# A change to a kernel

A Trainium2 kernel in Tile. Each change is traced through the code before it is run; then its result is given, and at the end why.

## The inputs

From the reference program:

~~~python
D_MODEL = 1024
BATCH = 1
SEQ = 128
DEPTH = 1
DEC_BATCH = 1
DEC_SEQ = 1024
PAST_LEN = 128
GRID_W = 64
MIX_WIDTH = D_MODEL
ATT_WIDTH = MIX_WIDTH // 2
SSM_WIDTH = MIX_WIDTH - ATT_WIDTH
HEAD_DIM = 64
N_ATT_HEADS = ATT_WIDTH // (2 * HEAD_DIM)
SSM_GROUP = 16
N_SSM_GROUPS = SSM_WIDTH // SSM_GROUP
SSM_STATE = 64
IN_WIDTH = 3 * ATT_WIDTH + SSM_WIDTH
D_FF = -(-8 * D_MODEL // (3 * 256)) * 256
N_MOD = 6
Q_BLOCK = 128
ROPE_BASE = 10000.0
NORM_EPS = 1e-6
kernel_name = "hybrid_diffattn_s5_prefix_dit_step"
~~~

The reference program's inputs, by name, type and shape:

~~~text
x_prompt: float32 [1, 128, 1024]
x_sample: float32 [1, 1024, 1024]
cache_k: float32 [1, 1, 128, 8, 64]
cache_v: float32 [1, 1, 128, 4, 128]
state_ssm_re: float32 [1, 1, 2, 32, 64]
state_ssm_im: float32 [1, 1, 2, 32, 64]
c: float32 [1, 1024]
c_ctx: float32 [1024]
w_mod: float32 [1, 1024, 6144]
b_mod: float32 [1, 6144]
norm_g: float32 [1, 4, 1024]
w_in: float32 [1, 1024, 2048]
lam_params: float32 [1, 4, 64]
subln_g: float32 [1, 128]
ssm_lambda_re: float32 [1, 2, 32, 64]
ssm_lambda_im: float32 [1, 2, 32, 64]
ssm_log_step: float32 [1, 2, 32]
ssm_b_re: float32 [1, 2, 32, 64, 16]
ssm_b_im: float32 [1, 2, 32, 64, 16]
ssm_c_re: float32 [1, 2, 32, 16, 64]
ssm_c_im: float32 [1, 2, 32, 16, 64]
ssm_d: float32 [1, 2, 512]
w_glu: float32 [1, 512, 512]
b_glu: float32 [1, 512]
w_o: float32 [1, 1024, 1024]
w_ffn_in: float32 [1, 1024, 5632]
w_ffn_out: float32 [1, 2816, 1024]
~~~

## The kernel

This version passes the check below. Parts that the changes do not touch are left out, as marked.

~~~python
import math
from contextlib import ExitStack
import numpy as np
import concourse.bass as bass
import concourse.tile as tile
from concourse import mybir
from concourse.masks import make_identity
from concourse._compat import with_exitstack
F32 = mybir.dt.float32
F32R = mybir.dt.float32r
BF16 = mybir.dt.bfloat16
I32 = mybir.dt.int32
AF = mybir.ActivationFunctionType
ALU = mybir.AluOpType
PSUM = bass.MemoryType.PSUM
DRAM = bass.MemoryType.DRAM
P = 128
D = 1024
KD = D // P
ATT = 512
NH = 4
HD = 64
NG = 32
GC = 16
NST = 64
DFF = 2816
NF = DFF // P
GRID_W = 64
L_CTX = 128
L_LAT = 1024
CH = 8
NCH = L_LAT // CH
NCC = L_CTX // CH
NS = NCH + NCC
NT = 9
NTOK = NT * P
NQ = NG // 4
NW = 256
EPS = 1e-6
# ... lines 40 to 45 stand in the diff
C1 = 6.28125
C2 = float(np.round((2.0 * math.pi - C1) * 2.0 ** 22) / 2.0 ** 22)
C3 = 2.0 * math.pi - C1 - C2
TWOPI = 6.283185
@with_exitstack
def tile_hybrid_step(
    ctx: ExitStack,
    tc: tile.TileContext,
    x_prompt, x_sample, cache_k, cache_v, state_re, state_im, c_lat, c_ctx,
    w_mod, b_mod, norm_g, w_in, lam_params, subln_g,
    lam_re, lam_im, log_step, b_re, b_im, c_re, c_im, d_skip,
    w_glu, b_glu, w_o, w_ffn_in, w_ffn_out, rope_cos, rope_sin,
    y_prompt, y_sample, new_k, new_v, new_re, new_im,
):
    nc = tc.nc
    V, A, G, PE, DMA = nc.vector, nc.scalar, nc.gpsimd, nc.tensor, nc.sync
    def pool(name, bufs=1, space=None, side=None):
        es = ExitStack()
        kw = dict(name=name, bufs=bufs, reuse_waits="tile")
        if space is not None:
            kw["space"] = space
        if side is not None:
            kw["side"] = side
        return es, es.enter_context(tc.tile_pool(**kw))
    xs_v = x_sample.rearrange("b (p j) d -> (b p) j d", j=CH)
    ys_v = y_sample.rearrange("b (p j) d -> (b p) j d", j=CH)
# ... lines 72 to 76 left out
    wfi = w_ffn_in[0].rearrange("(k p) n -> p k n", p=P)
    wfo = w_ffn_out[0].rearrange("(f p) n -> p f n", p=P)
    wgl = w_glu[0].rearrange("(k p) n -> p k n", p=P)
    def x_rows(t):
        return xs_v[:, t, :] if t < CH else xp_v
    def y_rows(t):
        return ys_v[:, t, :] if t < CH else yp_v
    _, dr = pool("scratch", space=DRAM)
    ctx.push(_)
    q_s = [dr.tile([P, ATT], F32, name=f"q_s{t}") for t in range(NT)]
    k_s = [dr.tile([P, ATT], F32, name=f"k_s{t}") for t in range(NT)]
    v_s = [dr.tile([P, ATT], F32, name=f"v_s{t}") for t in range(NT)]
    u_c = dr.tile([P, ATT], F32, name="u_c")
    y_c = dr.tile([P, ATT], F32, name="y_c")
    kk_s = [dr.tile([P, 15 * GC], F32, name=f"kk_s{i}") for i in range(NQ)]
    mat_s = [dr.tile([P, 2, 1088], F32, name=f"mat_s{i}") for i in range(NQ)]
# ... lines 93 to 98 stand in the diff
    ident = cst.tile([P, P], F32, name="ident")
    make_identity(nc, ident)
    identr = cst.tile([P, P], F32R, name="identr")
    A.copy(identr, ident)
    silc = cst.tile([P, KD, 32], F32, name="silc")
    gT = cst.tile([P, 4, KD], F32, name="gT")
    mods = {n: cst.tile([P, 2, KD], F32, name=n) for n in ("sh1", "sc1", "sh2", "sc2")}
    nlam = cst.tile([P, 1], F32, name="nlam")
    gsub = cst.tile([P, 1], F32, name="gsub")
    bglu = cst.tile([P, 4], F32, name="bglu")
    def rsqrt(pl, ss, n, scale, tag):
        v = pl.tile([P, n], F32, tag=tag + "v", name=tag + "v")
        V.tensor_scalar(v, ss, scale, EPS, ALU.mult, ALU.add)
        yi = pl.tile([P, n], I32, tag=tag + "i", name=tag + "i")
        V.tensor_single_scalar(yi, v.bitcast(I32), 1, op=ALU.logical_shift_right)
        V.tensor_scalar(yi, yi, -1, 0x5F3759DF, ALU.mult, ALU.add)
        cur = yi.bitcast(F32)
        y = pl.tile([P, n], F32, tag=tag + "y", name=tag + "y")
        f = pl.tile([P, n], F32, tag=tag + "f", name=tag + "f")
        for _ in range(3):
            V.tensor_mul(f, cur, cur)
            V.scalar_tensor_tensor(f, f, -0.5, v, ALU.mult, ALU.mult)
            V.scalar_tensor_tensor(y, f, 1.5, cur, ALU.add, ALU.mult)
            cur = y
        return y
    def exp_exact(pl, out, x, tag):
        sh = list(x.shape)
# ... lines 126 to 134 left out
        acc = pl.tile(sh, F32, tag=tag + "a", name=tag + "a")
        cs = [1.0 / math.factorial(i) for i in range(8)]
        V.tensor_scalar(acc, r, cs[7], None, ALU.mult)
        for i in range(6, 0, -1):
            V.scalar_tensor_tensor(acc, acc, cs[i], r, ALU.add, ALU.mult)
        V.scalar_tensor_tensor(out, acc, 1.0, e.bitcast(F32), ALU.add, ALU.mult)
    pst_es, pst = pool("pst", space=PSUM)
    ps1_es, ps1 = pool("ps1", space=PSUM)
    def ps_t(name):
        return pst.tile([P, 512], F32, tag="t", bufs=2, name=name)
    pu_es, su = pool("pu", side="left")
    pp_es, pp = pool("pp", side="left")
    pw1_es, pw1 = pool("pw1", side="left")
    p0s_es, p0s = pool("p0s", side="left")
    pb_es, pb = pool("pb", side="right")
    p0_es, p0 = pool("p0", side="right")
    p0c_es, p0c = pool("p0c", side="right")
    p0d_es, p0d = pool("p0d", side="right")
    man = tc.manual_schedule()
    man.__enter__()
    wm_raw = {}
    def load_wm(pl, c0, n, k, bufs, tag="wm"):
        w = pl.tile([P, n], F32, tag=tag, bufs=bufs, name=f"wm{c0}_{k}")
        DMA.dma_start(w, wmod[:, k, c0:c0 + n])
        wm_raw[c0, k] = w
    xt = {}
    def load_x(t):
        xt[t] = p0.tile([P, D], F32, tag=f"x{t}", name=f"x{t}")
        DMA.dma_start(xt[t], x_rows(t))
    G.memset(silc, 0.0)
    cc = p0s.tile([P, 2, KD], F32, name="cc")
    DMA.dma_start(cc[:, 0, :], c_lat.rearrange("b (p k) -> (b p) k", k=KD))
    DMA.dma_start(cc[:, 1, :], c_ctx.rearrange("(p k) -> p k", k=KD))
# ... lines 168 to 175 left out
    A.activation(silc[:, :, 0:2].rearrange("p k m -> p m k"), cc, AF.Silu)
# ... lines 177 to 198 left out
    def load_win(c0, kp):
        raw = pw1.tile([P, 2, NW], F32, tag="wraw", bufs=2, name="wraw")
        if c0 == GLU:
            DMA.dma_start(raw, wgl[:, kp % 2 * 2:kp % 2 * 2 + 2, kp // 2 * NW:(kp // 2 + 1) * NW])
        else:
            DMA.dma_start(raw, win[:, 2 * kp:2 * kp + 2, c0:c0 + NW])
        win_raw[c0, kp] = raw
    def split_win(c0, kp):
        raw = win_raw.pop((c0, kp))
        pl = p1c if (CHUNKS + [GLU]).index(c0) % 2 else pw1
        wh = pl.tile([P, 2, NW], F32R, tag="wh", bufs=4, name="wh")
        wl = pl.tile([P, 2, NW], F32R, tag="wl", bufs=4, name="wl")
        A.copy(wh, raw)
        V.tensor_sub(wl, raw, wh)
        win_w[c0, kp] = (wh, wl)
    CHUNKS = [1536, 1536 + NW, 1024, 1024 + NW, 512, 512 + NW, 0, NW]
    GLU = 2048
    WSEQ = [(c, kp) for c in CHUNKS + [GLU] for kp in range(4)]
    wpos = {"load": 0, "split": 0}
    later = []
    def win_load(n):
        for _ in range(n):
# ... lines 221 to 223 left out
    def win_split(n):
        for _ in range(n):
            if wpos["split"] < len(WSEQ):
                while wpos["load"] <= wpos["split"]:
# ... lines 228 to 230 left out
                later.append(lambda: win_load(max(0, wpos["split"] + 2 - wpos["load"])))
    wr0 = p0s.tile([P, 2048], F32, tag="wm", bufs=4, name="wr0")
    DMA.dma_start(wr0.rearrange("p (k n) -> p k n", k=KD), win[:, :, CHUNKS[0]:CHUNKS[0] + NW])
# ... lines 234 to 236 left out
    for t in range(4, NT):
        load_x(t)
    for r, src in enumerate((c_re, c_im)):
        DMA.dma_start(craw[:, :, r, :], src[0].rearrange("d g c p -> (d g) c p"))
    for r, src in enumerate((b_re, b_im)):
        DMA.dma_start(braw[:, r, :], src[0].rearrange("d g p c -> (d g) (p c)"))
# ... lines 243 to 251 left out
    th = p0s.tile([64, 2, NST], F32, name="th")
    V.tensor_scalar(th[:, 0, :], lim, step, None, ALU.mult)
    V.tensor_scalar(th[:, 1, :], th[:, 0, :], 8.0, None, ALU.mult)
    tn = p0s.tile([64, 2, NST], F32, name="tn")
    V.tensor_scalar(tn, th, INV2PI, MAGIC, ALU.mult, ALU.add)
    V.tensor_scalar(tn, tn, -MAGIC, None, ALU.add)
    for cv in (C1, C2):
        V.scalar_tensor_tensor(th, tn, -cv, th, ALU.mult, ALU.add)
    tl = p0s.tile([64, 2, NST], F32, name="tl")
    V.tensor_scalar(tl, tn, -C3, None, ALU.mult)
    tr = p0s.tile([64, 2, NST], F32, name="tr")
    V.tensor_add(tr, th, tl)
# ... lines 264 to 267 left out
    A.activation(cs, tr, AF.Sin, scale=0.5)
# ... lines 269 to 275 left out
    den, ta, tb, nr, tc_ = tt
    V.tensor_mul(den, lr, lr)
    V.tensor_mul(ta, lim, lim)
    V.tensor_add(den, den, ta)
    V.reciprocal(den, den)
    V.tensor_scalar(nr, qd[:, 0, :], -1.0, None, ALU.add)
    V.tensor_mul(ta, nr, lr)
    V.tensor_mul(tb, qd[:, 1, :], lim)
    V.tensor_add(ta, ta, tb)
    V.tensor_mul(qd[:, 2, :], ta, den)
    V.tensor_mul(ta, qd[:, 1, :], lr)
    V.tensor_mul(tb, nr, lim)
    V.tensor_sub(ta, ta, tb)
    V.tensor_mul(qd[:, 3, :], ta, den)
    r2, rl = th[:, 1, :], tl[:, 1, :]
    V.tensor_scalar(ta, r2, 12288.0, -12288.0, ALU.add, ALU.add)
    V.tensor_sub(tb, r2, ta)
    V.tensor_add(tb, tb, rl)
    V.tensor_scalar(tb, tb, INV2PI, None, ALU.mult)
    V.scalar_tensor_tensor(tb, ta, INV2PI - INVHI, tb, ALU.mult, ALU.add)
    V.tensor_scalar(ta, ta, INVHI, None, ALU.mult)
    V.tensor_add(tc_, ta, tb)
    V.tensor_scalar(qd[:, 7, :], tc_, 192.0, -192.0, ALU.add, ALU.add)
    V.tensor_sub(ta, ta, qd[:, 7, :])
    V.tensor_add(qd[:, 8, :], ta, tb)
# ... lines 301 to 306 left out
    lp = p0s.tile([P, 2, HD], F32, name="lp")
# ... lines 308 to 310 left out
    V.tensor_mul(lp, lamv[:, :, 0, :], lamv[:, :, 1, :])
    V.tensor_reduce(ls, lp, mybir.AxisListType.X, ALU.add)
# ... lines 313 to 319 left out
    for d, cols in enumerate(((0, NCH), (NCH - 1, NS - 1))):
# ... lines 321 to 327 left out
    def mod_mm(ps, c0, nq, k):
        for q in range(4):
            PE.matmul(ps[32 * q:32 * q + 32, :], silc[:, k, :],
# ... lines 331 to 346 left out
    for b0 in range(0, NQD, 8):
        nb = min(8, NQD - b0)
        pt = ps_t(f"pq{b0}")
# ... lines 350 to 356 left out
        for two in range(2):
            sl = slice(64 * two, 64 * two + 64)
            V.tensor_copy(prq[sl, b0 + s - 4:b0 + nb - 4, :],
                          pt[sl, s * 64:nb * 64].rearrange("p (n u t) -> p n u t", n=nb - s, t=2)[:, :, :, two])
    pt = ps_t("pgb")
# ... lines 362 to 366 left out
    pt = ps_t("ph0")
# ... lines 368 to 373 left out
    TG = [(0, 4), (4, 8), (8, 9)]
# ... lines 375 to 378 left out
        A.activation(jx, xt[t], AF.Square, accum_out=ss[:, t:t + 1])
# ... lines 380 to 392 left out
    for lo, n in ((1, 1), (2, 2), (4, 4)):
        yr = pw[:, 0, lo, :][:, None, :].to_broadcast([P, n, 64])
        yi = pw[:, 1, lo, :][:, None, :].to_broadcast([P, n, 64])
        xr, xi = pw[:, 0, 1:1 + n, :], pw[:, 1, 1:1 + n, :]
# ... lines 397 to 422 left out
    def h_mm(gi, k, pt):
        t0, t1 = TG[gi]
# ... lines 425 to 434 left out
            h0p[k] = ps1.tile([P, 512], F32, tag="mm", bufs=3, name="pt")
# ... lines 436 to 459 left out
    hh, hl, ht = {}, {}, {}
    def h_alloc(pl, gi):
        t0, t1 = TG[gi]
        n = (t1 - t0) * P
        ht[gi] = [[pl.tile([P, n], F32R, name=f"{s}{gi}_{k}") for k in range(KD)] for s in ("hh", "hl")]
# ... lines 465 to 467 left out
    def h_part(gi, k, eng):
        t0, t1 = TG[gi]
# ... lines 470 to 477 left out
        hf = p0.tile([P, 512], F32, tag="hf", bufs=3, name="hf")[:, :n]
# ... lines 479 to 503 left out
        pt = ps_t(f"pb{hf_}")
# ... lines 505 to 511 left out
    def bc_c(hf_):
# ... lines 513 to 516 left out
        for d in range(2):
            def src(sl):
                return pc[sl].rearrange("p (c d q g) -> p d q g c", d=2, q=NQ, g=4)[:, d]
            def dst(i, sl):
# ... lines 521 to 524 left out
    def bc_a(r):
        for d in range(2):
            src = pw[:, r].rearrange("p m (q d g) -> p d q g m", d=2, g=4)[:, d]
            if d:
                src = src[:, :, :, ::-1]
            A.copy(apw[:, r, :, 4 * d:4 * d + 4, :], src)
    mt = [p0c.tile([P, GC, NQ, 4], F32, name=f"mt{i}") for i in range(2)]
    def bc_m(d, E):
        fr = dq(fre)[:, d][:, None].to_broadcast([P, GC, NQ, 4])
# ... lines 534 to 547 left out
    def build(pb2, Q, d, st):
        def prod(dst, i1, i2, m0, nm):
            s = slice(4 * d, 4 * d + 4)
            v = [prm[:, Q, i, s, None, :].to_broadcast([P, 4, nm, GC]) for i in (i1, i2)]
            a = [apw[:, r, Q, s, m0:m0 + nm][:, :, :, None].to_broadcast([P, 4, nm, GC]) for r in (0, 1)]
            tmp = pb2.tile([P, 4, 9, GC], F32, tag="btmp", bufs=2, name="btmp")
            G.tensor_tensor(tmp[:, :, 0:nm], v[0], a[0], ALU.mult)
            V.tensor_mul(dst, v[1], a[1])
            V.tensor_add(dst, dst, tmp[:, :, 0:nm])
# ... lines 557 to 561 left out
        st[d] = (o, sm)
    def build_pe(pb2, Q, d, st):
        o, sm = st[d]
        pt = ps_t("psm")
# ... lines 566 to 589 left out
    def build_steps(pb2):
        st = [{} for _ in range(NQ)]
# ... lines 592 to 601 left out
    def win_mm(c0, t):
        ps = ps1.tile([P, 512], F32, tag="mm", bufs=3, name="ps_in")[:, 0:NW]
        (a, off), (b, _) = hh[t], hl[t]
        for k in range(KD):
            w = win_w[c0, k // 2]
            wh, wl = w[0][:, k % 2, :], w[1][:, k % 2, :]
# ... lines 608 to 612 left out
    def win_evac(c0, t, ps):
        if c0 >= 1536:
# ... lines 615 to 619 left out
            else:
                st = p1c.tile([P, NW], F32, tag="st", bufs=3, name="st")
# ... lines 622 to 624 left out
        st = p1c.tile([P, NW], F32, tag="st", bufs=3, name="st")
# ... lines 626 to 628 left out
        else:
# ... lines 630 to 635 left out
            s5 = st.rearrange("p (h a b e) -> p b h a e", a=2, b=2, e=16)
            r5 = rope["rs"][:, t, :].rearrange("p (a e) -> p a e", a=2)[:, None].to_broadcast([P, nh, 2, 16])
# ... lines 638 to 640 left out
        dst = (q_s, k_s, v_s)[sec][t]
        on_act = sec == 2 or t == CH
        def store():
            q = A if on_act else DMA
            q.dma_start(dst[:, cq:cq + NW], st)
            if t == CH and sec:
                o = (None, new_k, new_v)[sec].rearrange("a b t h e -> (a b t) (h e)")
                q.dma_start(o[:, cq:cq + NW], st)
# ... lines 649 to 652 left out
    def ssm_pipe(sp, Q):
# ... lines 654 to 661 left out
        A.activation(f2, f0, AF.Identity, bias=magic)
# ... lines 663 to 669 left out
        A.activation(f2, f0, AF.Identity, bias=magic)
# ... lines 671 to 675 left out
        o, gi = Q // 2, (Q % 2) * 4
# ... lines 677 to 683 left out
        r0 = 32 * o
# ... lines 685 to 706 left out
        def tmp(n):
            return sp.tile([P, 2, 2, NS], F32, tag=n, bufs=2, name=n)
# ... lines 709 to 811 left out
        pt = ps_t("pf")
# ... lines 813 to 816 left out
        for r, dst in enumerate((new_re, new_im)):
            DMA.dma_start(dst[0, 0].rearrange("d g p -> (d g) p"), f3[:, 64 * r:64 * r + 64])
        pt = ps_t("pyc")
# ... lines 820 to 844 left out
    def mod_steps(pl):
# ... lines 846 to 855 left out
        for n, (s, k) in enumerate(mseq):
# ... lines 857 to 859 left out
            if k == 0:
                ps = ps1.tile([P, 512], F32, tag="pmod", bufs=1, name="pmod")[:, 0:NW]
# ... lines 862 to 870 left out
            if k == KD - 1:
# ... lines 872 to 876 left out
                if s in (0, 3):
                    def gates(s=s, br=br, rows=rows):
                        V.tensor_add(rows, rows, br[:, 0])
                        V.tensor_mul(rows, rows, br[:, 1])
                        def store():
                            for q in range(4):
                                DMA.dma_start(gate_s[s // 3][:, q * NW:(q + 1) * NW], rows[32 * q:32 * q + 2, :])
# ... lines 884 to 898 left out
    def kv_steps(ktp):
        kins = {}
        def load(t):
            kin = ktp.tile([P, 2 * NH, HD], F32, tag="kin", bufs=2, name="kin")
            src = cache_k.rearrange("a b t h e -> (a b t) h e") if t < 0 else \
# ... lines 904 to 922 left out
        for n, t in enumerate(seq):
            split(n + 1)
            ks = kss.pop(n)
            for h2 in range(2):
# ... lines 927 to 930 left out
                dst = kvd["c"][:, h2 * 4:h2 * 4 + 4, :] if t == CH else \
# ... lines 932 to 948 left out
    def glu_mm(pl, c):
        zh, zl = zsp.pop(c)
        n = min(KC, L_LAT - c * KC)
        for m in range(4):
            ps = ps1.tile([P, 512], F32, tag="mm", bufs=3, name="pg")
            for k in range(4):
                wh, wl = win_w[GLU, m // 2 * 2 + k // 2]
# ... lines 956 to 1065 left out
    side = front_side()
    STEPS = [(c0, t) for c0 in CHUNKS for t in range(NT)]
    EVERY = 3
    for s, (c0, t) in enumerate(STEPS):
# ... lines 1070 to 1077 left out
        mm = win_mm(c0, t)
        part = True
        for n in range(KD // 2):
            ps = [next(mm) for _ in range(2)][0]
# ... lines 1082 to 1089 left out
    for _ in side:
# ... lines 1091 to 1094 left out
    def rsqrt_pool(pl, ss, n, scale, tag, bufs=1, split=False):
# ... lines 1096 to 1112 left out
    order = [CH] + list(range(CH))
# ... lines 1114 to 1118 left out
    def q_split(t, late=False):
        qin = tl_[t]["qin"]
        qh, ql = [pa.tile([P, 2 * NH, 2, HD], F32R, tag=n, bufs=1, name=n) for n in ("qh", "ql")]
        A.activation(qh[:, :, 0, :], qin, AF.Copy, scale=0.125)
# ... lines 1123 to 1126 left out
    def q_low(t):
        d = tl_[t]
        V.scalar_tensor_tensor(d["ql"][:, :, 0, :], d["qin"], 0.125, d["qh"][:, :, 0, :], ALU.mult, ALU.subtract)
        for x in (d["qh"], d["ql"]):
            G.tensor_scalar(x[:, :, 1, :], x[:, :, 0, :], 1.0, 0.0, ALU.mult, ALU.add)
    def q_trans(t, h):
        pt = ps_t("pq").bitcast(F32R)
        for m in range(2):
            for i, s in enumerate((tl_[t]["qh"], tl_[t]["ql"])):
                PE.transpose(pt[:, (2 * m + i) * P:(2 * m + i + 1) * P],
                             s[:, 2 * h + m].rearrange("p a e -> p (a e)"), identr)
        A.copy(tl_[t]["qT"][:, 2 * h:2 * h + 2].rearrange("p h a n -> p (h a n)"), pt)
    units = [(t, h) for t in order for h in range(NH)]
    us = {}
    def dims(t):
        return (NT, 3, KC, kvd["l"]) if t < CH else (1, 1, P, kvd["c"])
    def qk(i, m):
        t, h = units[i]
        nk, nc3, cw, K = dims(t)
        if m == 0:
            us[i] = dict(mx=pa.tile([P, 2], F32, tag="mx", bufs=4, name="mx"),
# ... lines 1148 to 1155 left out
        u["S"].append(S)
        V.tensor_reduce(u["mx"][:, m:m + 1], S[:, 0:nc3, 0:cw], mybir.AxisListType.XY, ALU.max, negate=True)
    def ex_(i, m):
# ... lines 1159 to 1162 left out
        A.activation(p[:, 0:nc3 * cw].rearrange("p (c n) -> p c n", n=cw), u["S"][m][:, 0:nc3, 0:cw], AF.Exp,
                     bias=u["mx"][:, m:m + 1], scale=1.0, accum_out=u["sm"][:, m:m + 1])
        u["p"].append(p)
# ... lines 1166 to 1174 left out
    def wtr(i, b0):
# ... lines 1176 to 1180 left out
        wT = u.setdefault("wT", {})[b0 // 3] = pa.tile([P, 3, P], F32, tag=f"wT{b0}", bufs=1, name="wT")
        b1 = min(nk, b0 + 3)
        pt = ps_t("pw")
        for b in range(b0, b1):
            PE.transpose(pt[:, (b - b0) * P:(b - b0 + 1) * P], u["p"][0][:, b * P:(b + 1) * P], ident)
        A.copy(wT[:, 0:b1 - b0, :].rearrange("p b n -> p (b n)"), pt[:, 0:(b1 - b0) * P])
    def pv(i):
        t, h = units[i]
        nk = dims(t)[0]
        u = us.pop(i)
        vv = vt if t < CH else vc[:, None, :]
        po = ps_t("po")[:, 0:P]
# ... lines 1193 to 1202 left out
    def o_red(t):
        d = tl_[t]
        V.tensor_reduce(d["ssq"], d["sq"], mybir.AxisListType.X, ALU.add)
        d["ro"] = rsqrt_pool(pa, d["ssq"], NH, 1.0 / P, "ro", split=True)
# ... lines 1207 to 1210 left out
    def o_store(t):
        d = tl_.pop(t)
        pt = ps_t("pot")
        for h in range(NH):
            PE.transpose(pt[:, h * P:(h + 1) * P], d["osb"][:, h, :], ident)
        oT = pa.tile([P, NH, P], F32, tag="oT", bufs=2, name="oT")
        A.activation(oT.rearrange("p h n -> p (h n)"), pt, AF.Identity, scale=gsub)
        DMA.dma_start(o_s[t], oT)
    wor = {}
    def wo_load(k):
        wor[k] = pmh.tile([P, KD, P], F32, tag="mx", bufs=2, name="wor")
        DMA.dma_start(wor[k].rearrange("p k n -> p (k n)"), wo[:, k, :])
    def wo_split(k, hf_):
        sl = slice(hf_ * 512, hf_ * 512 + 512)
        raw = wor[k].rearrange("p k n -> p (k n)")
        A.copy(woh[k][:, sl], raw[:, sl])
        G.tensor_tensor(wol[k][:, sl], raw[:, sl], woh[k][:, sl], ALU.subtract)
        if hf_ and k + 2 < KD:
            wo_load(k + 2)
    ts_ = {}
    def mx_load(t):
        mx_ = pmh.tile([P, KD, P], F32, tag="mx", bufs=2, name="mxt")
        DMA.dma_start(mx_[:, 0:4, :], o_s[t])
        DMA.dma_start(mx_[:, 4:8, :], z2_s[t // 3][:, :, (t % 3) * P:(t % 3 + 1) * P])
        ts_[t] = dict(mx=mx_)
    def mx_split(t):
        mx_ = ts_[t]["mx"]
        mh = pmh.tile([P, KD, P], F32R, tag="mh", bufs=2, name="mh")
        ml = pmh.tile([P, KD, P], F32R, tag="ml", bufs=2, name="ml")
        A.copy(mh[:, 0:4], mx_[:, 0:4])
        A.activation(mh[:, 4:8], mx_[:, 4:8], AF.Copy, scale=0.5)
        V.tensor_sub(ml[:, 0:4], mx_[:, 0:4], mh[:, 0:4])
        V.scalar_tensor_tensor(ml[:, 4:8], mx_[:, 4:8], 0.5, mh[:, 4:8], ALU.mult, ALU.subtract)
        ts_[t].update(mh=mh, ml=ml)
    def wo_mm(t):
        ps = psw.tile([P, 2, 512], F32, tag="mm", bufs=3, name="pso")
        mh, ml = ts_[t]["mh"], ts_[t]["ml"]
        for k in range(KD):
            for i, (l, r) in enumerate(((mh, woh), (mh, wol), (ml, woh))):
                for hf_ in range(2):
                    PE.matmul(ps[:, hf_, :], l[:, k, :], r[k][:, hf_ * 512:(hf_ + 1) * 512],
                              start=(k == 0 and i == 0), stop=(k == KD - 1 and i == 2))
            yield
        ts_[t]["ps"] = ps.rearrange("p a n -> p (a n)")
    gl_es, gl = pool("gl", side="left")
    z_split(gl, 1)
    gms = glu_mm(gl, 0)
    next(gms)
    z_split(gl, 2)
    for _ in gms:
        pass
    tm_es.close()
    vp_es, vp = pool("vp", side="right")
    vt = vp.tile([P, NT, ATT], F32, name="vt")
    vc = vp.tile([P, ATT], F32, name="vc")
    pa_es, pa = pool("pa", side="right")
    for t in (CH, 0):
        q_load(t)
    DMA.dma_start(vc, v_s[CH])
    DMA.dma_start(vt[:, 0, :], cache_v.rearrange("a b t h e -> (a b t) (h e)"))
    for t in range(CH):
        DMA.dma_start(vt[:, 1 + t, :], v_s[t])
    for _ in glu_mm(gl, 1):
        pass
    q_split(CH)
    for _ in glu_mm(gl, 2):
        pass
    gl_es.close()
    pw1_es.close()
    pp_es.close()
    pu_es.close()
    ps1_es.close()
    pw_es, pwo = pool("pwo", side="left")
    woh = [pwo.tile([P, D], F32R, name=f"woh{k}") for k in range(KD)]
    wol = [pwo.tile([P, D], F32R, name=f"wol{k}") for k in range(KD)]
    pmh_es, pmh = pool("pmh", side="left")
    psa_es, psa = pool("psa", space=PSUM)
    for h in range(NH):
        q_trans(order[0], h)
    q_split(order[1])
# ... lines 1291 to 1294 left out
    for i in range(-2, N):
# ... lines 1296 to 1310 left out
        if i == N - 6:
            mx_load(order[0])
        if i == N - 3:
            mx_split(order[0])
        if i == N - 2:
            psa_es.close()
            psw_es, psw = pool("psw", space=PSUM)
            first = wo_mm(order[0])
        if i >= N - 2:
            for _ in range(3):
                next(first, None)
        if i >= 0:
            pv(i)
        if j < N:
            t, h = units[j]
            tj = order.index(t)
            if tj + 1 < NT:
                q_trans(order[tj + 1], h)
            if h == NH - 1 and tj + 2 < NT:
                q_split(order[tj + 2], True)
            qk(j, 1)
            if h == NH - 1 and tj + 2 < NT:
                q_low(order[tj + 2])
# ... lines 1334 to 1336 left out
        if i >= 0:
            h = i % NH
            if h == NH - 1:
                o_sq(order[ti])
            if ti > 0:
                tp = order[ti - 1]
# ... lines 1343 to 1348 left out
            if h == 0 and ti + 2 < NT:
                q_load(order[ti + 2])
    for _ in first:
        pass
    mx_load(order[1])
    mx_split(order[1])
    mx_load(order[2])
    tp = order[-1]
    o_red(tp)
    o_norm(tp)
    second = wo_mm(order[1])
    for _ in range(4):
        next(second)
    o_store(tp)
    for _ in second:
        pass
    mx_split(order[2])
    mx_load(order[3])
# ... lines 1367 to 1377 stand in the diff
            g = pl.tile([P, D], F32, tag=tags[m], bufs=1, name=f"gg{i}{m}")
# ... lines 1379 to 1589 stand in the diff
        'ssm_c_re', 'ssm_c_im', 'ssm_d', 'w_glu', 'b_glu', 'w_o', 'w_ffn_in', 'w_ffn_out']
_OUTS = [((1, L_CTX, D), 'float32'), ((1, L_LAT, D), 'float32'),
         ((1, 1, L_CTX, 2 * NH, HD), 'float32'), ((1, 1, L_CTX, NH, 2 * HD), 'float32'),
         ((1, 1, 2, NG, NST), 'float32'), ((1, 1, 2, NG, NST), 'float32')]
def _rope_tables():
    tok = (np.arange(P)[:, None] * CH + np.arange(CH)[None, :])
    half = HD // 2
    inv = (np.float32(10000.0) ** (-np.arange(0, half, 2, dtype=np.float32) / np.float32(half))).astype(np.float32)
    ar = (tok // GRID_W).astype(np.float32)[..., None] * inv
    ac = (tok % GRID_W).astype(np.float32)[..., None] * inv
    cos = np.concatenate([np.cos(ar), np.cos(ar), np.cos(ac), np.cos(ac)], -1).astype(np.float32)
    sin = np.concatenate([np.sin(ar), np.sin(ac)], -1).astype(np.float32)
    return cos, sin
def kernel(**inputs):
    import concourse.bacc as _bacc
    import concourse.tile as _tile
# ... lines 1606 to 1610 left out
    named += list(zip(("rope_cos", "rope_sin"), _rope_tables()))
    for name, value in named:
        a = np.ascontiguousarray(value)
        arrays[f"in_{name}_dram"] = a
        args.append(nc.dram_tensor(f"in_{name}_dram", a.shape, _mybir.dt.from_np(a.dtype), kind="ExternalInput").ap())
    for i, (shape, dtype) in enumerate(_OUTS):
        dt = _mybir.dt.from_np(np.dtype(dtype))
        args.append(nc.dram_tensor(f"out_{i}_dram", shape, dt, kind="ExternalOutput").ap())
# ... lines 1619 to 1622 left out
~~~

## The check

Each version is built for the chip and then run in the instruction-level simulator with its race detector on. The run must end, and the outputs must be finite and agree with the reference within bounds. A version can fail by a data race, a semaphore race, a deadlock, NaN or inf, wrong values, a read of memory that it has not written, or a refusal by the build. The simulator fills memory that was never written with NaN and refuses most reads of bytes that still belong to an earlier tile. Tile gives a tile its slot at its first write; tiles of one tag take their slots in the order in which the code first writes them, while other ready work may be reordered; a deadlock over slots is found when the kernel is built.

## Change 1, to the kernel above

~~~diff
--- before.py
+++ after.py
@@ -40,6 +40,7 @@
 LAM_INIT = 0.8 - 0.6
 NKEY = NTOK
 KC = 384
+NB = 288
 MAGIC = 12582912.0
 INV2PI = 1.0 / (2.0 * math.pi)
 INVHI = 2608.0 / 16384.0
@@ -93,6 +94,7 @@
     z2_s = [dr.tile([P, 4, KC], F32, name=f"z2_s{i}") for i in range(3)]
     o_s = [dr.tile([P, 4, P], F32, name=f"o_s{t}") for t in range(NT)]
     x1_s = [dr.tile([P, D], F32, name=f"x1_s{t}") for t in range(NT)]
+    g_s = [dr.tile([P, NTOK], F32, name=f"g_s{f}") for f in range(NF)]
     gate_s = [dr.tile([2, D], F32, name=f"gate_s{i}") for i in range(2)]
     _, cst = pool("const")
     ctx.push(_)
@@ -1367,11 +1369,30 @@
     pa_es.close()
     vp_es.close()
     kvd["es"].close()
-    h2_es, h2p = pool("h2p", side="right")
-    h2h = [h2p.tile([P, KD, KC], F32R, name=f"h2h{c}") for c in range(3)]
-    h2l = [h2p.tile([P, KD, KC], F32R, name=f"h2l{c}") for c in range(3)]
-    pf0_es, pf0 = pool("pf0", side="right")
-    pm_es, pmx = pool("pmx", side="left")
+    rp_es, rp = pool("rp", side="right")
+    w0_es, w0 = pool("w0", side="right")
+    pm_es, pmx = pool("pmx", side="right")
+    slots = {"r": rp}
+    def slot(tag, shape=(P, 4, NB), dt=F32R):
+        return slots[tag[0]].tile(list(shape), dt, tag=tag, bufs=1, name=tag)
+    quart = [{n: slot(f"r{4 * b + i}", dt=F32) for i, n in enumerate(("A11", "A12", "A21", "A22"))} for b in range(2)]
+    aop = {}
+    def a_split(n, b, src, th, tl, eng=None):
+        h, l = slot(th), slot(tl)
+        A.copy(h, src)
+        (eng or V).tensor_tensor(l, src, h, ALU.subtract)
+        aop[n, b] = (h, l)
+    def a_sum(b, which, eng):
+        q = quart[b]
+        if which == "S1":
+            eng.tensor_tensor(q["A22"], q["A21"], q["A22"], ALU.add)
+        elif which == "S3":
+            eng.tensor_tensor(q["A21"], q["A11"], q["A21"], ALU.subtract)
+        elif which == "S2":
+            eng.tensor_tensor(q["A11"], q["A22"], q["A11"], ALU.subtract)
+        else:
+            eng.tensor_tensor(q["A12"], q["A12"], q["A11"], ALU.subtract)
+    WHERE = {"S1": "A22", "S3": "A21", "S2": "A11", "S4": "A12"}
     def gate_rows(pl, i, tags):
         out = []
         for m in range(2):
@@ -1379,211 +1400,366 @@
             DMA.dma_start(g, gate_s[i][m:m + 1, :].to_broadcast([P, D]))
             out.append(g)
         return out
-    def xr_load(t):
+    def xr_load(n):
         xr = pmx.tile([P, D], F32, tag="xr", bufs=1, name="xr")
-        DMA.dma_start(xr, x_rows(t))
-        ts_[t]["xr"] = xr
-    def post_ab(ta, tb):
-        st = pmx.tile([P, 2], F32, tag="st", bufs=2, name="st")
-        if tb is None or ta is None:
-            V.memset(st, 1.0)
-        if ta is not None:
-            a = ts_[ta]
-            a["x1"] = pmx.tile([P, D], F32, tag="x1", bufs=3, name="x1")
-            A.activation(a["x1"], a["ps"], AF.Square, accum_out=st[:, 0:1])
-        if tb is not None:
-            b = ts_[tb]
-            jk = b["ps"] if ta is not None else pmx.tile([P, D], F32, tag="xr", bufs=1, name="jk")
-            A.activation(jk, b["x1"], AF.Square, accum_out=st[:, 1:2])
-        r = rsqrt(pmx, st, 2, 1.0 / D, "ra")
-        if tb is not None:
-            G.tensor_scalar(b["x1"], b["x1"], r[:, 1:2], 0.0, ALU.mult, ALU.add)
-        if ta is not None:
-            V.scalar_tensor_tensor(a["x1"], a["ps"], r[:, 0:1], gg1[0 if ta < CH else 1], ALU.mult, ALU.mult)
-            V.tensor_add(a["x1"], a["x1"], a["xr"])
-            DMA.dma_start(x1_s[ta], a["x1"])
-    def post_c(t):
-        d = ts_.pop(t)
-        mi = 0 if t < CH else 1
-        hf = pmx.tile([P, KD, P], F32, tag="hf", bufs=1, name="hf")
+        DMA.dma_start(xr, x_rows(order[n]))
+        ts_[order[n]]["xr"] = xr
+    def post_a(n):
+        t = order[n]
+        d = ts_[t]
+        st = pmx.tile([P, 1], F32, tag="st", bufs=2, name="st")
+        d["x1"] = pmx.tile([P, D], F32, tag="x1", bufs=2, name="x1")
+        A.activation(d["x1"], d["ps"], AF.Square, accum_out=st)
+        r = rsqrt(pmx, st, 1, 1.0 / D, "ra")
+        V.scalar_tensor_tensor(d["x1"], d["ps"], r, gg1[0 if t < CH else 1], ALU.mult, ALU.mult)
+        V.tensor_add(d["x1"], d["x1"], d["xr"])
+    def post_b(n):
+        d = ts_[order[n]]
+        st = pmx.tile([P, 1], F32, tag="st", bufs=2, name="st")
+        d["xn"] = pmx.tile([P, D], F32, tag="xn", bufs=1, name="xn")
+        A.activation(d["xn"], d["x1"], AF.Square, accum_out=st)
+        DMA.dma_start(x1_s[order[n]], d["x1"])
+        r = rsqrt(pmx, st, 1, 1.0 / D, "ra")
+        V.tensor_scalar(d["xn"], d["x1"], r, None, ALU.mult)
+    def post_c(n):
+        d = ts_.pop(order[n])
+        mi = 0 if order[n] < CH else 1
         for h in range(2):
             pt = ps_t("pt2")
             for j in range(4):
                 k = 4 * h + j
-                PE.transpose(pt[:, j * P:(j + 1) * P], d["x1"][:, k * P:(k + 1) * P], ident)
+                PE.transpose(pt[:, j * P:(j + 1) * P], d["xn"][:, k * P:(k + 1) * P], ident)
             for j in range(4):
                 k = 4 * h + j
-                A.activation(hf[:, k, :], pt[:, j * P:(j + 1) * P], AF.Identity,
-                             bias=mods["sh2"][:, mi, k:k + 1], scale=mods["sc2"][:, mi, k:k + 1])
-        sl = slice(t % 3 * P, t % 3 * P + P)
-        A.copy(h2h[t // 3][:, :, sl], hf)
-        V.tensor_sub(h2l[t // 3][:, :, sl], hf, h2h[t // 3][:, :, sl])
-    gg1 = gate_rows(pmx, 0, ("gg", "hf"))
-    xr_load(order[0])
-    fw = {}
-    def f_load(f, i):
-        d = fw.setdefault(f, {})
-        d["raw", i] = (pf if f and i else pf0).tile([P, KD, P], F32, tag="raw", bufs=1, name="raw")
-        DMA.dma_start(d["raw", i], wfi[:, :, i * DFF + f * P:i * DFF + (f + 1) * P])
-    def f_split(f, i):
-        d = fw[f]
-        if i == 0:
-            pl = pf0 if f % 2 == 0 else pf
-            d["wh"] = pl.tile([P, 2, KD, P], F32R, tag="fwh", bufs=1, name="fwh")
-            d["wl"] = pl.tile([P, 2, KD, P], F32R, tag="fwl", bufs=1, name="fwl")
-        A.copy(d["wh"][:, i], d["raw", i])
-        V.tensor_sub(d["wl"][:, i], d["raw", i], d["wh"][:, i])
-    post_ab(order[0], None)
-    for n in range(2, NT + 1):
+                c = n * P
+                while c < (n + 1) * P:
+                    e = min((n + 1) * P, (c // NB + 1) * NB)
+                    q = c // NB
+                    dst = quart[q % 2]["A%d%d" % (1 + q // 2, 1 + h)]
+                    A.activation(dst[:, j, c - q * NB:e - q * NB], pt[:, j * P + c - n * P:j * P + e - n * P],
+                                 AF.Identity, bias=mods["sh2"][:, mi, k:k + 1], scale=mods["sc2"][:, mi, k:k + 1])
+                    c = e
+    gg1 = gate_rows(pmx, 0, ("gg", "xn"))
+    xr_load(0)
+    raw, wop = {}, {}
+    wlp = {}
+    wring = [("w0", i) for i in range(6)]
+    wpool = {"w0": w0}
+    def w_load(f):
+        if f >= NF:
+            return
+        for i, kh in ((0, 0), (1, 0), (1, 1), (0, 1)):
+            raw[f, i, kh] = wpool["w0" if f % 2 == 0 else "wl"].tile([P, 4, P], F32, tag=f"raw{f % 2}{i}{kh}", bufs=1,
+                                                                    name="raw")
+            DMA.dma_start(raw[f, i, kh], wfi[:, 4 * kh:4 * kh + 4, i * DFF + f * P:i * DFF + (f + 1) * P])
+    def w_split(f, n, src):
+        pl, i = wring.pop(0)
+        wring.append((pl, i))
+        h, l = [wpool[pl].tile([P, 4, P], F32R, tag=f"w{x}{i}", bufs=1, name=f"w{x}") for x in "hl"]
+        A.copy(h, src)
+        V.tensor_sub(l, src, h)
+        wop[f, n] = (h, l)
+    def w_step(f, s):
+        if f >= NF:
+            return
+        r11, r12, r21, r22 = raw[f, 0, 0], raw[f, 1, 0], raw[f, 0, 1], raw[f, 1, 1]
+        if s == 0:
+            w_split(f, 1, r11)
+        elif s == 1:
+            V.tensor_sub(r11, r12, r11)
+            t2 = wlp["t2"] = w0.tile([P, 4, P], F32, tag="t2", bufs=1, name="t2")
+            V.tensor_sub(t2, r22, r11)
+            w_split(f, 6, t2)
+        elif s == 2:
+            w_split(f, 5, r11)
+        elif s == 3:
+            V.tensor_sub(r12, r22, r12)
+            w_split(f, 7, r12)
+        elif s == 4:
+            w_split(f, 2, r21)
+        elif s == 5:
+            w_split(f, 3, r22)
+        else:
+            V.tensor_sub(r21, r21, wlp["t2"])
+            w_split(f, 4, r21)
+    for n in range(2, NT):
         if n + 2 < NT:
             mx_load(order[n + 2])
-        xr_load(order[n - 1])
-        if n in (4, 6):
-            f_load(0, n // 2 - 2)
-        post_ab(order[n - 1], order[n - 2])
-        if n - 3 >= 0:
-            post_c(order[n - 3])
-        if n < NT:
-            for _ in wo_mm(order[n]):
-                pass
+        if n == 2:
+            post_a(0)
+            post_b(0)
+            xr_load(1)
+            post_c(0)
+        post_a(n - 1)
+        xr_load(n)
+        post_b(n - 1)
         if n + 1 < NT:
             mx_split(order[n + 1])
-        if n in (5, 7):
-            f_split(0, n // 2 - 2)
+        if n == 4:
+            a_split("A11", 0, quart[0]["A11"], "r8", "r9")
+        if n == 5:
+            a_split("A12", 0, quart[0]["A12"], "r10", "r11")
+        if n == 3:
+            w_load(0)
+        if n in (4, 5, 6):
+            for s in (0, 1, 2, 3, 4, 6)[2 * n - 8:2 * n - 6]:
+                w_step(0, s)
+        mm = wo_mm(order[n])
+        for _ in range(6):
+            next(mm)
+        post_c(n - 1)
+        for _ in mm:
+            pass
+        if n == NT - 1:
+            a_split("A22", 0, quart[0]["A22"], "r12", "r13")
+            for s in ("S1", "S3", "S2", "S4"):
+                a_sum(0, s, G)
+    post_a(NT - 1)
+    pmh_es.close()
+    pw_es.close()
     psw_es.close()
     psf_es, psf_ = pool("psf", space=PSUM)
-    def f_mm(f, c, i, tag=None):
-        d = fw[f]
-        ps = psf_.tile([P, 2, 512], F32, tag="o", bufs=2, name="fg")[:, 0, :KC] if tag == "o" else (psf_.tile([P, 512], F32, tag="g", bufs=2, name="fg") if i == 0 or tag == "g" else ps_t("fu"))[:, :KC]
-        for k in range(KD):
-            PE.matmul(ps, d["wh"][:, i, k, :], h2h[c][:, k, :], start=(k == 0), stop=False)
-            PE.matmul(ps, d["wh"][:, i, k, :], h2l[c][:, k, :], start=False, stop=False)
-            PE.matmul(ps, d["wl"][:, i, k, :], h2h[c][:, k, :], start=False, stop=(k == KD - 1))
-        return ps
-    pg = {(0, 0): f_mm(0, 0, 0), (0, 1): f_mm(0, 0, 1, "g")}
-    post_ab(None, order[-1])
-    post_c(order[-2])
-    pg[1, 0] = f_mm(0, 1, 0, "o")
-    post_c(order[-1])
+    lp_es, lp = pool("lp", side="left")
+    wl_es, wl = pool("wl", side="left")
+    slots["l"] = lp
+    wpool["wl"] = wl
+    wring.insert(0, ("wl", 6))
+    w_load(1)
+    MUL = {1: ("A11", 1), 2: ("A12", 2), 3: ("S4", 3), 4: ("A22", 4), 5: ("S1", 5), 6: ("S2", 6), 7: ("S3", 7)}
+    tmp_pool = {}
+    later = []
+    def tmp(n, b):
+        return tmp_pool[b].tile([P, NB], F32, tag=f"{n}{b}", bufs=1, name=n)
+    def g_store(f, b, h, g):
+        later.append(lambda: DMA.dma_start(g_s[f][:, (2 * h + b) * NB:(2 * h + b + 1) * NB], g))
+    un = {}
+    def prod(f, i, b):
+        u = un.setdefault((f, b), {})
+        ps = u[i] = psf_.tile([P, 512], F32, tag="m", bufs=6, name=f"m{i}")[:, 0:NB]
+        (ah, al), (wh, wl_) = aop[MUL[i][0], b], wop[f, i]
+        for k in range(4):
+            for j, (w, a) in enumerate(((wh, ah), (wh, al), (wl_, ah))):
+                PE.matmul(ps, w[:, k, :], a[:, k, :], start=(k == 0 and j == 0), stop=(k == 3 and j == 2))
+        def ready(n, *need, into=None):
+            if n not in u and all(x in u for x in need):
+                u[n] = u[into] if into else tmp(n, b)
+                return True
+        if ready("s1", 1):
+            A.copy(u["s1"], u[1])
+        if ready("u2", 6, "s1"):
+            V.tensor_add(u["u2"], u[6], u["s1"])
+        if ready("u4", 5, "u2"):
+            V.tensor_add(u["u4"], u[5], u["u2"])
+        if ready("u3", 7, "u2"):
+            V.tensor_add(u["u3"], u[7], u["u2"])
+        if ready("c", 5, "u3", "u4", into="u2"):
+            V.tensor_add(u["c"], u[5], u["u3"])
+        if ready("g2", 4, "u3", into="u3"):
+            V.tensor_add(u["g2"], u[4], u["u3"])
+            A.activation(u["g2"], u["g2"], AF.Silu)
+        if ready("sg", 2, "s1"):
+            V.tensor_add(u["sg"], u[2], u["s1"])
+            A.activation(u["sg"], u["sg"], AF.Silu)
+        if ready("g1", 3, "u4", into="u4"):
+            V.tensor_add(u["g1"], u[3], u["u4"])
+        if "g1" in u and "sg" in u and u.setdefault("d1", True):
+            V.tensor_mul(u["g1"], u["g1"], u["sg"])
+            g_store(f, b, 0, u["g1"])
+            u["d1"] = False
+        if "g2" in u and "c" in u and u.setdefault("d2", True):
+            V.tensor_mul(u["g2"], u["g2"], u["c"])
+            g_store(f, b, 1, u["g2"])
+            u["d2"] = False
+    def flush():
+        now, later[:] = list(later), []
+        for x in now:
+            x()
+    tmp_pool[0] = wl
+    prod(0, 1, 0)
+    prod(0, 4, 0)
+    a_split("S1", 0, quart[0]["A22"], "l0", "l1")
+    w_step(0, 5)
+    post_b(NT - 1)
+    prod(0, 2, 0)
+    a_split("S2", 0, quart[0]["A11"], "l4", "l5", G)
+    prod(0, 5, 0)
+    a_split("S3", 0, quart[0]["A21"], "l2", "l3")
+    a_split("S4", 0, quart[0]["A12"], "l6", "l7")
+    prod(0, 6, 0)
+    prod(0, 7, 0)
+    post_c(NT - 1)
+    a_split("A11", 1, quart[1]["A11"], "l8", "l9", G)
+    a_split("A12", 1, quart[1]["A12"], "l10", "l11", G)
+    prod(0, 3, 0)
     pm_es.close()
-    pmh_es.close()
-    pw_es.close()
-    pf_es, pf = pool("pf", side="left")
-    def f_load2(f):
-        fw[f]["raw2"] = pf.tile([P, D], F32, tag="raw2", bufs=1, name="raw2")
-        DMA.dma_start(fw[f]["raw2"], wfo[:, f, :])
-    def f_split2(f):
-        d = fw[f]
-        d["w2h"] = pf.tile([P, D], F32R, tag="w2h", bufs=2, name="w2h")
-        d["w2l"] = pf.tile([P, D], F32R, tag="w2l", bufs=2, name="w2l")
-        A.copy(d["w2h"], d["raw2"])
-        V.tensor_sub(d["w2l"], d["raw2"], d["w2h"])
-    def f_out(f, t):
-        d = fw[f]
-        gh, gl = d[t // 3]
-        sl = slice((t % 3) * P, (t % 3 + 1) * P)
-        ps = psf_.tile([P, 2, 512], F32, tag="o", bufs=2, name="fo")
-        for i, (l, r) in enumerate(((gh, d["w2h"]), (gh, d["w2l"]), (gl, d["w2h"]))):
-            for hf_ in range(2):
-                PE.matmul(ps[:, hf_, :], l[:, sl], r[:, hf_ * 512:(hf_ + 1) * 512],
-                          start=(i == 0), stop=(i == 2))
-        ps = ps.rearrange("p a n -> p (a n)")
-        if f == 0:
-            V.tensor_copy(acc[t], ps)
-        else:
-            V.tensor_add(acc[t], acc[t], ps)
-    acc = [pf.tile([P, D], F32, name=f"acc{t}") for t in range(NT)]
-    f_load2(0)
-    f_load(1, 0)
-    f_load(1, 1)
-    x1r, fb = {}, {}
-    def fin_load(t):
-        x1r[t] = fb[t]
-        DMA.dma_start(x1r[t], x1_s[t])
-    fr = {}
-    def fin_a(t0, n=3, eng=rsqrt_pool):
-        s1 = pf.tile([P, n], F32, tag=f"s{t0}", bufs=1, name="s1")
-        jk = pf.tile([P, D], F32, tag="jk", bufs=1, name="jk")
-        for t in range(t0, t0 + n):
-            A.activation(jk, acc[t], AF.Square, accum_out=s1[:, t - t0:t - t0 + 1])
-        y = eng(pf, s1, n, 1.0 / D, f"rc{t0}")
-        for t in range(t0, t0 + n):
-            fr[t] = y[:, t - t0:t - t0 + 1]
-    def fin_b(t, pool_add=True):
-        V.scalar_tensor_tensor(acc[t], acc[t], fr[t], gg2[0 if t < CH else 1], ALU.mult, ALU.mult)
-        if pool_add:
-            G.tensor_tensor(acc[t], acc[t], x1r[t], ALU.add)
-        else:
-            V.tensor_add(acc[t], acc[t], x1r[t])
-        DMA.dma_start(y_rows(t), acc[t])
-        if t + 7 < NT:
-            fin_load(t + 7)
-    for f in range(NF):
-        last = f == NF - 1
-        for c in range(3):
-            g = pf.tile([P, KC], F32, tag="g", bufs=2, name="g")
-            gh = pf.tile([P, KC], F32R, tag="gh", bufs=5, name="gh")
-            gl = pf.tile([P, KC], F32R, tag="gl", bufs=5, name="gl")
-            p0_ = pg.pop((c, 0), None) or f_mm(f, c, 0)
-            A.activation(g, p0_, AF.Silu)
-            if f:
-                f_out(f - 1, 3 * c)
-            if last and c:
-                for t in range(3 * c - 3, 3 * c):
-                    f_out(f, t)
-                fin_a(3 * c - 3)
-            if c < 2 and not last:
-                f_split(f + 1, c)
-                if f + 2 < NF:
-                    f_load(f + 2, c)
-            if c == (0 if last else 2):
-                f_split2(f)
-                if not last:
-                    f_load2(f + 1)
-            p1_ = pg.pop((c, 1), None) or f_mm(f, c, 1)
-            V.tensor_mul(g, g, p1_)
-            A.copy(gh, g)
-            if f:
-                f_out(f - 1, 3 * c + 1)
-            V.tensor_sub(gl, g, gh)
-            fw[f][c] = (gh, gl)
-            if f:
-                f_out(f - 1, 3 * c + 2)
-            if last and c == 1:
-                for t in range(3):
-                    fin_b(t)
-            if last:
-                if c == 0:
-                    raw = [pl.tile([P, KD, P], F32, tag="raw", bufs=1, name="x1ra") for pl in (pf0, pf)]
-                    raw2 = pf.tile([P, D], F32, tag="raw2", bufs=1, name="x1rb")
-                    pl = pf0 if (f - 1) % 2 == 0 else pf
-                    rh = pl.tile([P, 2, KD, P], F32, tag="fwh", bufs=1, name="x1rc")
-                    rl = pl.tile([P, 2, KD, P], F32, tag="fwl", bufs=1, name="x1rd")
-                    bufs_ = [x.rearrange("p k n -> p (k n)")
-                             for x in raw + [rh[:, 0], rh[:, 1], rl[:, 0], rl[:, 1]]]
-                    bufs_.append(raw2)
-                    for t in range(NT):
-                        fb[t] = bufs_[t % len(bufs_)]
-                    for t in range(7):
-                        fin_load(t)
-        if f:
-            fw.pop(f - 1)
-        if f == 2:
-            gg2 = gate_rows(pf, 1, ("gg0", "gg1"))
-    for t in range(6, NT):
-        f_out(NF - 1, t)
-        if t == 6:
-            fin_a(6, 1)
-        fin_b(t - 3)
-    fin_a(7, 2, rsqrt)
-    for t in range(6, NT):
-        fin_b(t, t == 6)
-    man.__exit__(None, None, None)
+    w1_es, w1 = pool("w1", side="right")
+    tmp_pool[1] = w1
+    flush()
+    a_split("A22", 1, quart[1]["A22"], "l12", "l13")
+    prod(0, 1, 1)
+    a_sum(1, "S1", V)
+    a_split("S1", 1, quart[1]["A22"], "l14", "r0")
+    prod(0, 2, 1)
+    a_sum(1, "S3", V)
+    a_sum(1, "S2", V)
+    a_split("S2", 1, quart[1]["A11"], "r3", "r7")
+    a_sum(1, "S4", V)
+    prod(0, 4, 1)
+    a_split("S3", 1, quart[1]["A21"], "r1", "r2")
+    prod(0, 5, 1)
+    a_split("S4", 1, quart[1]["A12"], "r4", "r6")
+    prod(0, 6, 1)
+    w_step(1, 0)
+    prod(0, 7, 1)
+    w_step(1, 1)
+    prod(0, 3, 1)
+    w_step(1, 2)
+    flush()
+    ORD = (1, 6, 5, 7, 2, 3, 4)
+    LEAD = 3
+    w_load(2)
+    wsteps = [(f, s) for f in range(1, NF) for s in range(7)][LEAD:]
+    FREE = {1: ("r8", "r9", "l8", "l9"), 6: ("l4", "l5", "r3", "r7"), 5: ("l0", "l1", "l14", "r0"),
+            7: ("l2", "l3", "r1", "r2"), 2: ("r10", "r11", "l10", "l11"), 3: ("l6", "l7", "r4", "r6"),
+            4: ("r12", "r13", "l12", "l13")}
+    free = ["r5"]
+    def take(shape, dt):
+        tag = free.pop(0)
+        return tag, slot(tag, shape, dt)
+    groups = [[0]] + [[1 + 2 * i, 2 + 2 * i] for i in range(9)] + [[19, 20, 21]]
+    fo, acc = {}, {}
+    def fo_load(f):
+        if f < NF:
+            d = fo[f] = dict(g=take((P, NTOK), F32), w=take((P, D), F32))
+            DMA.dma_start(d["w"][1], wfo[:, f, :])
+            DMA.dma_start(d["g"][1], g_s[f])
+    def fo_split(f):
+        d = fo[f]
+        for n, m in (("w", D), ("g", NTOK)):
+            h, l = take((P, m), F32R), take((P, m), F32R)
+            A.copy(h[1], d[n][1])
+            V.tensor_sub(l[1], d[n][1], h[1])
+            free.append(d[n][0])
+            d[n] = (h, l)
+    def fo_drop(f):
+        d = fo.pop(f)
+        for n in "gw":
+            free.extend(x[0] for x in d[n])
+    def fo_mm(ps, grp, i, halves):
+        m = [(f, a, b) for f in grp for a, b in ((0, 0), (0, 1), (1, 0))]
+        for n, (f, a, b) in enumerate(m):
+            for hf_ in halves:
+                PE.matmul(ps[:, hf_, :], fo[f]["g"][a][1][:, i * P:(i + 1) * P],
+                          fo[f]["w"][b][1][:, hf_ * 512:(hf_ + 1) * 512], start=(n == 0), stop=(n == len(m) - 1))
+    for f in range(1, NF):
+        for n, i in enumerate(ORD):
+            flush()
+            if wsteps:
+                w = wsteps.pop(0)
+                w_step(*w)
+                if w[1] == 6:
+                    later.append(lambda f=w[0] + 2: w_load(f))
+            if f == NF - 1:
+                if i == 5:
+                    fo_load(0)
+                if i == 2:
+                    fo_split(0)
+                if i in (3, 4):
+                    fo_load(i - 2)
+            for b in range(2):
+                prod(f, i, b)
+            if f == NF - 1:
+                free.extend(FREE[i])
+    flush()
     psf_es.close()
     pst_es.close()
-    pf_es.close()
-    pf0_es.close()
-    h2_es.close()
+    w1_es.close()
+    w0_es.close()
+    wl_es.close()
+    pso_es, pso = pool("pso", space=PSUM)
+    px_es, px = pool("px", side="right")
+    slots["p"] = px
+    free.extend(f"p{i}" for i in range(6))
+    x1r = {}
+    def x1_load(i):
+        if i < NT:
+            x1r[i] = px.tile([P, D], F32, tag="x1r", bufs=3, name="x1r")
+            DMA.dma_start(x1r[i], x1_s[order[i]])
+    def fin_a(i):
+        s = px.tile([P, 1], F32, tag="s1", bufs=2, name="s1")
+        jk = px.tile([P, D], F32, tag="jk", bufs=1, name="jk")
+        A.activation(jk, acc[i], AF.Square, accum_out=s)
+        x1r[i] = (x1r[i], s)
+    def fin_b(i):
+        x, s = x1r.pop(i)
+        r = rsqrt(px, s, 1, 1.0 / D, "rc")
+        V.scalar_tensor_tensor(acc[i], acc[i], r, gg2[0 if order[i] < CH else 1], ALU.mult, ALU.mult)
+        G.tensor_tensor(acc[i], acc[i], x, ALU.add)
+        def store():
+            DMA.dma_start(y_rows(order[i]), acc[i])
+            x1_load(i + 3)
+        later.append(store)
+    for gi, grp in enumerate(groups):
+        nxt = groups[gi + 1] if gi + 1 < len(groups) else []
+        nn = groups[gi + 2] if gi + 2 < len(groups) else []
+        last = not nxt
+        for i in range(NT):
+            at = range(1, NT, NT // max(1, len(nxt)))
+            if i in at and at.index(i) < len(nxt):
+                fo_split(nxt[at.index(i)])
+            at = range(2, NT, NT // max(1, len(nn)))
+            if i in at and at.index(i) < len(nn):
+                fo_load(nn[at.index(i)])
+            flush()
+            if last and i == NT - 1:
+                break
+            ps = pso.tile([P, 2, 512], F32, tag="o", bufs=4, name="fo")
+            fo_mm(ps, grp, i, (0, 1))
+            ps = ps.rearrange("p a n -> p (a n)")
+            if gi == 0:
+                acc[i] = take((P, D), F32)[1]
+                A.copy(acc[i], ps)
+            else:
+                V.tensor_add(acc[i], acc[i], ps)
+            if last:
+                fin_a(i)
+                if i:
+                    fin_b(i - 1)
+        if gi == 2:
+            gg2 = gate_rows(px, 1, ("gg0", "gg1"))
+        if gi == len(groups) - 3:
+            for i in range(3):
+                x1_load(i)
+        if not last:
+            for f in grp:
+                fo_drop(f)
+    i = NT - 1
+    s = px.tile([P, 2], F32, tag="s2", bufs=1, name="s2")
+    res = []
+    for hf_ in range(2):
+        cs_ = slice(hf_ * 512, hf_ * 512 + 512)
+        ps = pso.tile([P, 2, 512], F32, tag="o", bufs=4, name="fo")
+        fo_mm(ps, grp, i, (hf_,))
+        rs = px.tile([P, 512], F32, tag=f"res{hf_}", bufs=1, name="res")
+        V.tensor_add(rs, acc[i][:, cs_], ps[:, hf_, :])
+        jk = px.tile([P, D], F32, tag="jk", bufs=1, name="jk")
+        A.activation(jk[:, 0:512], rs, AF.Square, accum_out=s[:, hf_:hf_ + 1])
+        res.append(rs)
+        if hf_ == 0:
+            fin_b(i - 1)
+    V.tensor_add(s[:, 0:1], s[:, 0:1], s[:, 1:2])
+    r = rsqrt(px, s[:, 0:1], 1, 1.0 / D, "rc")
+    flush()
+    for hf_ in range(2):
+        cs_ = slice(hf_ * 512, hf_ * 512 + 512)
+        V.scalar_tensor_tensor(res[hf_], res[hf_], r, gg2[0][:, cs_], ALU.mult, ALU.mult)
+        V.tensor_add(res[hf_], res[hf_], x1r[i][:, cs_])
+        DMA.dma_start(y_rows(order[i])[:, cs_], res[hf_])
+    man.__exit__(None, None, None)
+    pso_es.close()
+    px_es.close()
+    rp_es.close()
+    lp_es.close()
 _INS = ['x_prompt', 'x_sample', 'cache_k', 'cache_v', 'state_ssm_re', 'state_ssm_im', 'c', 'c_ctx',
         'w_mod', 'b_mod', 'norm_g', 'w_in', 'lam_params', 'subln_g',
         'ssm_lambda_re', 'ssm_lambda_im', 'ssm_log_step', 'ssm_b_re', 'ssm_b_im',
~~~

### Trace

1. The diff, hunk by hunk.
- Hunk 1: `NB = 288`, a quarter of NTOK = 1152.
- Hunk 2: DRAM tiles `g_s[f]`, [128, 1152].
- Hunk 3a: `h2h/h2l` give way to tagged slots `r*`, `l*`, `p*`; `quart[b]` holds four F32 [128, 4, 288] tiles; `a_split`, `a_sum`.
- Hunk 3b: `post_a/b/c` replace `post_ab`; tags `xr`, `x1` (bufs 2), `xn`; `w_load/w_split/w_step` with a ring of weight slots.
- Hunk 3c: a seven-product Winograd scheme, PSUM tag `m` (bufs 6), stores to `g_s`.
- Hunk 3d: output matmuls with a `free` list of tags, PSUM tag `o` (bufs 4), final norm.

2. Algebra. Rows of A are token halves, columns k halves; B11, B12, B21, B22 are `r11, r12, r21, r22`.
- S1 = A21+A22, S3 = A11−A21, S2 = S1−A11, S4 = A12−S2; each operand is still unchanged when read, in both b orders.
- T1 = B12−B11 (product 5), `t2` = B22−T1 (6), T3 = B22−B12 (7). Step 6 gives B21−T2 = −T4, so product 4 is added.
- `sg` = silu(P1+P2), `g1` = P3+u4, `g2` = silu(P4+u3), `c` = P5+u3. These are C11, C12, C21, C22.
- `c` goes into `u2` only once `u3` and `u4` exist; `g2` overwrites `u3` after `c`, because 5 and 7 are always present by then. For (0,0): order 1,4,2,5,6,7,3; at 7, `c` precedes `g2` in the code. Correct.

3. Filling `quart`. Token block q maps to `quart[q%2]`, row 1+q//2. `quart[0]` A11/A12 (0..287) are complete after `post_c(2)` at n=3, and are split at n=4, 5. A21/A22 of b=0 (576..863) are complete after `post_c(6)` at n=7, used at n=8. b=1 (864..1151) needs `post_c(8)`, which precedes its splits. Store column `(2*h+b)*NB` matches q.

4. Tags in `pmx`. `xr` bufs 1: `xr_load(n)` follows `post_a(n-1)`, its last reader. `x1` bufs 2: x1(n−1) needs x1(n−3), finished by `post_b(n-3)`. `gg1[1]` shares `xn`: last read in `post_a(0)` (t = CH), before `post_b(0)` writes `xn`. `ps` for order[0], order[1] come from `first`, `second`. `mx_split(order[n+1])` reuses a slot whose matmuls, `wo_mm(order[n-1])`, were already issued. No cycle.

5. Weight ring. f=0 takes w0 slots 0..5 for products 1,6,5,7,2,4; product 3 takes `wl` 6 after the insert. The ring is then 0,1,2,3,4,5,6.
- `w_step(1,0)` takes slot 0 after `prod(0,1,1)`; (1,1) slot 1 after `prod(0,6,1)`; (1,2) slot 2 after `prod(0,5,1)`.
- f=1, n=0..3: steps 3..6 take slots 3,4,5,6, all f=0 weights already consumed. So f=1 has 1,6,5,7,2,3,4 on 0..6.
- n=4,5,6 take slots 0,1,2 for f+1, whose products 1,6,5 ran at n=0,1,2. Each needed weight is split three trips ahead.
- `w_load(f+2)` follows step 6 of f, the last raw reader, and is flushed at n=4; its first use is a full f later. `w_load(2)` follows step 5 of f=0; `w_load(3)` comes at f=1. `t2` is rewritten at n=5, after step 6 at n=3.

6. PSUM. `psf` 6 banks + `pst` 2 = 8; later `pso` 4×2 = 8 after both close. For (0,0): P1 is copied, P4 held until product 7, P2 freed, P5 held until 7; product 3 is the seventh tile and reuses P1's. (0,1), order 1,2,4,5,6,7,3: at most five live. Steady state: P5 (tiles 4,5 of 14) is last read at product 7 (tiles 6,7), before tile 10 is written. Each vector add has one PSUM input. Each group opens with `start=True` on its own tile.

7. `tmp` tags (bufs 1) against deferred stores. `u4` is stored after product 3 (n=5), flushed at n=6; `u3` after product 4 (n=6), flushed at n=0 of the next f, rewritten at n=3. The (0,0) stores are flushed before b=1 starts. `g_s[0..2]` are complete before `fo_load` at f=21; `g_s[21]` is flushed after the loop.

8. Slot aliasing for b=1. `r0` (A11 of b=0) is taken after its S2 split; r3, r1, r2 likewise; `r7` after the S1 split and the S2 sum that reads A22; `r4` after the S2 split and `a_sum(1,"S4")`; `r6` after S3's split. `r5` alone remains, as `free` says.

9. Free list counts. At f=21: 1+8 = 9 before `fo_load(0)`; `fo_split(0)` has 15; the end holds 21, plus 6 `p` = 27.
- gi=0: nxt [1,2] gives `range(1,9,4)` = 1,5; loads at 2,6. Net −4 −4 −9 (acc) leaves 10; drop gives 14.
- Middle groups: −2,−2,−2,−2 gives 6 at least 4 during a split; drop gives 14.
- gi=8: loads at 2,5,8: 14→12→10→(i=5 split)8→6→4; drop 12. gi=9: splits at 1,4,7: 12→10→8→6; drop. No empty pop.
- Tags are appended only after their last reader is written. FREE matches the splits. [128,1152] F32 is 4608 B, the slot size.

10. Space per partition, FFN phase. rp 14×4608 = 64512; lp 15×4608 = 69120; w0 8192+24576+2048 = 34816; wl 8192+4096+5×1152 (5760; `sg`, `s1`, `u2`, `u3`, `u4`) = 18048; pmx: gg 4096, xn 4096, xr 4096, x1 8192 = 20480 plus small tiles. Sum 206976, plus const: ident 512, identr 512, silc 1024, small about 500, near 209700. The Trainium skill, "SBUF — State Buffer", gives about 208 KiB = 212992 usable. About 3 KiB remain. Earlier phase: pwo 65536 + pmh 24576 + 64512 + 34816 + 20480 = 209920, plus const about 2500 and rsqrt tiles about 200: about 212600, under about 208 KiB by very little. Left-out pools are not counted. Output phase: 64512+69120+27648+12288+4096+8192+4096 fits.

11. Operands. GpSimd `tensor_tensor` writes F32R `l` from F32 and F32R, the form `wo_split` prints; all its operands are in SBUF. DMAs target F32 tiles only, so no cast. Pool release: left closes wl, then lp; right closes pmx, w1, w0, px, rp in stack order. `pmh_es.close()` follows the last `wo_mm`.

12. Final stage. `x1_load(0..2)` at gi=8; `fin_b(i)` queues `x1_load(i+3)`. `x1r[8]` comes from store 5, flushed at i=7, before use; it stays a tile since `fin_a(8)` is skipped. `fin_b(7)` runs at `hf_==0`. order[8] = 7 < CH, so `gg2[0]` is right; token column i·128 maps to order[i]. Its `x1r` slot held x1r[5], read before.

13. Precision. Sums are formed in fp32, then split in high and low parts with three products; the cancellation costs a few bits. The bound is not printed.

14. Weighing. No certain fault appears. The nearest risks are the SBUF total in the `w_o` phase, within a few hundred bytes of the limit, then added rounding. The riskiest new access is the retake of `r4` and `r7` while `quart[1]` is live, closed for `r7` by `a_sum(1, "S2", V)` standing before `a_split("S2", 1, ...)` and for `r4` by `a_sum(1, "S4", V)` standing before `a_split("S4", 1, ...)`. The version is expected to pass.

Verdict before the run: it passes the check (chance of passing: 66 in 100).

### Result

The version passed the check.

## Why change 1 passed

A near version deadlocked:

~~~text
DeadlockException: Deadlock detected!
Tile wh_9431 (needed by I-9433, InstTensorCopy from kernel.py::1459) is waiting for a slot of tag 'wh0' of pool 'w0' (bufs=1); all of that tag's slots are held by wh_8766.
If the tiles on a line above must be live at the same time, raise bufs= for their tag or give some of them another tag.
  line 1820, in kernel: with _tile.TileContext(nc) as tc:
~~~

From that version to this one (the hunks that bear on the fault; one other is left out):

~~~diff
--- before.py
+++ after.py
@@ -1524,5 +1524,5 @@
     slots["l"] = lp
     wpool["wl"] = wl
-    wring.append(("wl", 6))
+    wring.insert(0, ("wl", 6))
     w_load(1)
     MUL = {1: ("A11", 1), 2: ("A12", 2), 3: ("S4", 3), 4: ("A22", 4), 5: ("S1", 5), 6: ("S2", 6), 7: ("S3", 7)}
~~~

The rule, from the code and the message: a `bufs=1` tag can be taken again only when every reader of its present tile can run first.

`wring` starts with six `w0` slots. The six early steps `(0, 1, 2, 3, 4, 6)` rotate it once, so slot 0 is at the head again. `wh0` then holds product 1's weights, which `prod(0, 1, 1)` still reads. `w_step(0, 5)` stands before that call.

`wring.insert(0, ("wl", 6))` gives that seventh split a fresh slot and leaves the ring as 0 to 6. Slot 0 is next taken by `w_step(1, 0)`, after `prod(0, 1, 1)`.

With `wring.append(("wl", 6))`, `w_step(0, 5)` pops slot 0. That fits the message: `wh_9431` waits for tag 'wh0' of pool 'w0', held by `wh_8766`. The message names line 1459, which by a count of the printed hunk is `A.copy(h, src)` in `w_split`. In the printed code the only tile of tag 'wh0' before `w_step(0, 5)` comes from `w_step(0, 0)`. The message does not print the rest of the cycle.

In this version `append` would close a cycle through tag `m` (not run): the tile of `prod(0, 3, 0)` needs those weights and is first written before that of `prod(0, 1, 1)`.

The deadlock is found at build, so no program results.

On a chip. No chip run of this version is shown, and a pass in the simulator leaves that open.

The trace in hindsight. The forecast was right. Step 5 decided it: it put product 3 on `wl` slot 6 "after the insert" and placed each retake after its last reader. Step 14 ranked SBUF space, rounding and the `r4`/`r7` retake as the risks and passed over the ring order, where the near version broke. Step 10 estimated the const and small tiles and left out unprinted pools; the build settles that it fits. Step 11 leaned on the form in `wo_split` for the GpSimd F32R write; the build accepted it. Step 13 had no printed bound; the check settles it for these inputs.

To carry over. Where a hand-kept ring hands out `bufs=1` tags and a slot is added part-way, write the ring out after every pop. Check that the tag at the head has no reader standing later in the code than the write that retakes it.
